# A change to a kernel

A Trainium2 kernel in Tile. Each change is traced through the code before it is run; then its result is given, and at the end why.

## The inputs

From the reference program:

~~~python
D_MODEL = 1024
BATCH = 1
SEQ = 256
DEPTH = 2
N_EVEN = (DEPTH + 1) // 2
N_ODD = DEPTH // 2
GROUP_WIDTH = D_MODEL // 2
RET_HEADS = 4
RET_HEAD_DIM = GROUP_WIDTH // RET_HEADS
RET_W = RET_HEADS * RET_HEAD_DIM
RET_THETA = 10000.0
DIFF_HEADS = 4
DIFF_HEAD_DIM = GROUP_WIDTH // (2 * DIFF_HEADS)
DIFF_V_DIM = 2 * DIFF_HEAD_DIM
DIFF_QK_W = 2 * DIFF_HEADS * DIFF_HEAD_DIM
DIFF_V_W = DIFF_HEADS * DIFF_V_DIM
ROPE_THETA = 500000.0
DIFF_ROT_DIM = DIFF_HEAD_DIM // 4
MLA_HEADS = 4
MLA_Q_RANK = 256
MLA_KV_RANK = 128
MLA_NOPE = 64
MLA_ROPE = 32
MLA_V = GROUP_WIDTH // MLA_HEADS
GLA_HEADS = 4
GLA_K_DIM = GROUP_WIDTH // 2 // GLA_HEADS
GLA_V_DIM = GROUP_WIDTH // GLA_HEADS
GLA_K_W = GLA_HEADS * GLA_K_DIM
GLA_V_W = GLA_HEADS * GLA_V_DIM
GLA_GATE_RANK = 16
GLA_TAU = 16.0
CHUNK = 64
Q_BLOCK = 128
N_GROUPS = 4
EXPERTS_PER_GROUP = 8
N_EXPERTS = N_GROUPS * EXPERTS_PER_GROUP
TOP_K_IN_GROUP = 2
D_EXPERT = 512
MOE_BLOCK = 128
ALPHA = (2.0 * DEPTH) ** 0.25
def setup_inputs(seed=0):
    out = dict(first_inputs(seed))
    for name, value in second_inputs(seed + 1).items():
        if name != "x":
            out[name + "_2"] = value
    return out
def setup_inputs(seed=0):
    import zlib
    import numpy as np
    out = dict(_drawn_inputs(seed))
    spreads = {}
    factors = {'ev_lk1': 6.237,
     'ev_lq2': 6.317,
     'ev_lk2': 2.933,
     'ev_subln': 8.0,
     'od_q_norm': 8.0,
     'od_w_uq': 3.669,
     'od_kv_norm': 8.0,
     'od_gla_w2_f': 4.565,
     'od_gla_w2_b': 4.024,
     'od_gla_norm': 8.0,
     'moe_b_grp': 8.0,
     'moe_b_exp': 8.0,
     'pool_scale_2': 8.0,
     'hgrn_norm_g_2': 8.0}
    for name, (base, spread) in spreads.items():
        noise = np.random.default_rng([zlib.crc32(name.encode()), seed]).standard_normal(out[name].shape)
        drawn = base * np.exp(spread * noise) if base else spread * noise
        out[name] = __import__('jax').numpy.asarray(drawn.astype(out[name].dtype))
    for name, factor in factors.items():
        out[name] = (out[name] * factor).astype(out[name].dtype)
    return out
~~~

## The kernel

This version passes the check below. Parts that the changes do not touch are left out, as marked.

~~~python
import math
from contextlib import ExitStack, contextmanager
import numpy as np
import concourse.bass as bass
import concourse.tile as tile
from concourse import mybir
F32 = mybir.dt.float32
F32R = mybir.dt.float32r
I32 = mybir.dt.int32
U32 = mybir.dt.uint32
AF = mybir.ActivationFunctionType
ALU = mybir.AluOpType
# ... lines 13 to 15 left out
P = 128
T = 256
D = 1024
KC = D // P
# ... lines 20 to 24 left out
EPS_RMS = 1e-6
NO_SYNC = mybir.DependencyInfo(mybir.DependencyClass.NoSync, mybir.DependencyReason.DATA)
QUARTERS = [(0, 0), (0, 1), (1, 0), (1, 1)]
HALVES = [(0, 0), (1, 0), (0, 1), (1, 1)]
class Net:
# ... lines 30 to 35 left out
        self.sb = pool("sb", 2)
        self.wk = pool("wk", 3)
        self.sm = pool("sm", 2)
        self.ps = pool("ps", 4, space=PSUM)
        self.acc = pool("acc", 1, space=PSUM)
# ... lines 41 to 44 left out
        self.seq, self.ahead, self.early, self.ready, self.last = [], [], [], [], {}
        self.turn, self.slots = 0, []
        self.pairs, self.late, self.ep = 0, [], None
    def constants(self):
# ... lines 49 to 61 left out
        self.half = self.cp.tile([P, 1], F32, name="half")
# ... lines 63 to 70 left out
    def phase(self, slots=""):
        with ExitStack() as es:
            pool = lambda name, bufs: es.enter_context(self.tc.tile_pool(name=self.nm(name), bufs=bufs, reuse_waits="tile"))
# ... lines 74 to 81 left out
        self.turn, self.slots = 0, []
    def nm(self, s):
        self.n += 1
        return f"{s}_{self.n}"
    def load(self, src):
        slots = self.slots or [(self.ring, "w")]
# ... lines 88 to 122 left out
    def split(self, src, n=2048, late=False):
        nc = self.nc
        hi = self.wk.tile([P, 2048], F32R, tag="wh", name=self.nm("wh"))
        lo = self.wk.tile([P, 2048], F32R, tag="wl", name=self.nm("wl"))
# ... lines 127 to 140 left out
        for _ in range(n):
# ... lines 142 to 177 left out
    def new_mT(self):
        return [self.wk.tile([P, KC, T], F32R, tag=t, name=self.nm("mT")) for t in ("wh", "wl")]
    def put_T(self, src, blk, k0, xT):
        nc = self.nc
        pt = self.ps.tile([P, 4, P], F32, tag="ps", name=self.nm("pt"))
# ... lines 183 to 197 left out
    def turned(self, out, src, j):
        self.nc.tensor.matmul(out, src, self.ident, is_transpose=True, start=j == 0, stop=False, skip_group_check=True)
    def residual(self, acc, xf, pieces=QUARTERS):
        for blk, h in pieces:
            for j in range(4):
                self.turned(acc[blk][h][:, j * P:j * P + P], xf[blk][h][:, j], j)
    def keep_busy(self, bank, n, any=None):
        bank = bank.rearrange("p a b -> p (a b)") if len(bank.shape) == 3 else bank
        for _ in range(n):
            self.nc.tensor.matmul(bank, self.zero, self.any if any is None else any, start=True, stop=True)
    def new_xf(self):
        return self.sb.tile([P, 4, P], F32, tag="xf", name=self.nm("xf"), bufs=4)
    def norm(self, acc, ln, parts, out=None, plan=None, order=QUARTERS, first=None, idle=0):
        nc, sm = self.nc, self.sm
        V, S, G = nc.vector, nc.scalar, nc.gpsimd
        z = [self.sb.tile([P, 2, 512], F32, tag="n", name=self.nm("n")) for _ in range(2)]
        gain, offset = ln if out is not None else (ln, self.offset[1])
        tile = lambda sh, name: sm.tile([P] + sh, F32, tag=name, name=self.nm(name))
        st, mv = ([tile(sh, n) for _ in range(2)] for sh, n in (([2, 6], "bn"), ([2], "mv")))
        rs = {}
        xf = [[None] * 2 for _ in range(2)]
        pts = {}
        def bn(blk, h):
            V.bn_stats(st[blk][:, h], acc[blk][h])
        def root(blk):
            V.bn_aggr(mv[blk], st[blk])
            rs[blk] = self.root(mv[blk][:, 1:2], EPS_LN / ALPHA ** 2)
        def gained(blk, h):
            V.scalar_tensor_tensor(z[blk][:, h], acc[blk][h], mv[blk][:, 0:1], gain[h], ALU.subtract, ALU.mult)
        def scaled(blk, h):
            S.activation(z[blk][:, h], z[blk][:, h], AF.Copy, scale=rs[blk])
        def last(blk, h):
            V.scalar_tensor_tensor(z[blk][:, h], z[blk][:, h], rs[blk], offset[:, h], ALU.mult, ALU.add)
            (S if h else nc.sync).dma_start(out[blk * P:(blk + 1) * P, h * 512:(h + 1) * 512], z[blk][:, h])
        def busy(blk, h, n):
            pts[blk, h] = self.bank([4, P])
            self.keep_busy(pts[blk, h], n)
        def turn(blk, h):
            if (blk, h) not in pts:
                pts[blk, h] = self.bank([4, P])
            for j in range(4):
                self.turned(pts[blk, h][:, j], z[blk][:, h, j * P:(j + 1) * P], j)
            nc.tensor.matmul(pts[blk, h], offset, self.pick[:, 4 * h:4 * h + 4].unsqueeze(2).to_broadcast([P, 4, P]),
                             start=False, stop=True, skip_group_check=True)
        def whole(blk, h, eng=S):
            xf[blk][h] = self.new_xf()
            return eng.copy(xf[blk][h], pts[blk, h]) if eng is S else V.tensor_copy(xf[blk][h], pts[blk, h])
        def hi(blk, h):
            S.copy(xT[0][:, 4 * h:4 * h + 4, blk * P:(blk + 1) * P], pts[blk, h])
        def lo(blk, h):
            dh, dl = (x[:, 4 * h:4 * h + 4, blk * P:(blk + 1) * P] for x in xT)
            return V.tensor_tensor(dl, pts[blk, h], dh.bitcast(F32), ALU.subtract)
        with self.tc.manual_schedule():
# ... lines 251 to 283 left out
            turn(0, 0)
            scaled(0, 1)
            turn(0, 1)
            if plan:
# ... lines 288 to 290 left out
                plan(xf, turn, whole)
# ... lines 292 to 297 left out
            for h in range(2):
                hi(0, h)
                lo(0, h)
# ... lines 301 to 306 left out
            turn(1, 0)
            turn(1, 1)
            for h in range(2):
                first(xT, 0, h, pairs[2], True)
            for h in range(2):
                hi(1, h)
                b = lo(1, h)
# ... lines 314 to 321 left out
    def ffn(self, pre, ln_i, out=None):
        with self.phase():
# ... lines 324 to 326 left out
            def first(x, blk, h, i, end):
                w0 = [t.rearrange("p (g k f) -> p g k f", g=2, k=KC) for t in self.ready[0]]
                for k in range(4 * h, 4 * h + 4):
                    nc.tensor.matmul(o0[blk], x[i // 2][:, k, blk * P:(blk + 1) * P], w0[i % 2][:, :, k], start=i == k == 0, stop=end and k == KC - 1)
            xf, (xh, _) = pre(first=first)
# ... lines 332 to 336 left out
            def do_down(c, hh, hl, pieces):
# ... lines 338 to 340 left out
                for blk, h in pieces:
                    s = slice((c % 2) * D + h * 512, (c % 2) * D + h * 512 + 512)
                    bs = slice(blk * P, (blk + 1) * P)
                    self.mm3(acc[blk][h], (hh[:, bs], hl[:, bs]), (dh[:, s], dl[:, s]), False, c == NFC - 1, skip_group_check=True)
# ... lines 345 to 347 left out
            def summed(h, bank):
                nc.vector.tensor_reduce(h, bank.rearrange("p i t -> p t i"), AX.X, ALU.add)
            def parted(h):
                hh = self.pb.tile([P, T], F32R, tag="hh", name=self.nm("hh"), bufs=KEPT)
                hl = self.pb.tile([P, T], F32R, tag="hl", name=self.nm("hl"), bufs=KEPT)
                two = nc.scalar.copy(hh, h), nc.vector.tensor_tensor(hl, h, hh.bitcast(F32), ALU.subtract)
# ... lines 354 to 364 left out
            for c in range(1, NFC):
                wh, wl = self.take()
# ... lines 367 to 369 left out
                for g, t in enumerate((sl, h)):
                    ps = self.ps.tile([P, 2, T], F32, tag="ps", name=self.nm("gu"))
                    for k in range(KC):
                        s = slice((g * KC + k) * P, (g * KC + k + 1) * P)
                        nc.tensor.matmul(ps, wh[:, s], x2[:, k], start=k == 0, stop=False, skip_group_check=True)
                        nc.tensor.matmul(ps[:, 0], wl[:, s], xh[:, k], start=False, stop=k == KC - 1, skip_group_check=True)
# ... lines 376 to 378 left out
                    if c == 1 and g == 0:
                        pt = self.bank([T])
                        for blk in range(2):
                            nc.tensor.transpose(pt[:, blk * P:(blk + 1) * P], h0[:, blk * P:(blk + 1) * P], self.ident)
                        done.append((0, *parted(pt)))
                nc.vector.scalar_tensor_tensor(h, sl, 0.5 / ALPHA, h, ALU.mult, ALU.mult)
                done.append((c, *parted(h)))
# ... lines 386 to 402 left out
    def router_weights(self, wr, br):
        nc = self.nc
        w = self.ep.tile([P, KC * 40], F32, tag="wr", name=self.nm("wr"), bufs=1)
        nc.sync.dma_start(w, wr)
        bb = self.ep.tile([P, 40], F32, tag="br", name=self.nm("br"), bufs=1)
        nc.sync.dma_start(bb, br.to_broadcast([P, 40]))
        return w, bb
    def router(self, w):
# ... lines 411 to 413 left out
        L, M, R, G = tile([40], "L"), tile([32], "M", F32R), tile([32], "R"), tile([32], "G")
        cnt = sm.tile([1, 32], F32, tag="r_cnt", name=self.nm("cnt"))
        b = {}
        def logits(xf, blk, h):
            if blk == h == 0:
                bank = self.acc.tile([P, 512], F32, tag="a00", name=self.nm("pl"))
                b["pl"] = bank[:, 0:80].rearrange("p (b e) -> p b e", b=2)
                b["pr"] = bank[:, 80:176].rearrange("p (b e) -> p b e", b=3)
            for k in range(4 * h, 4 * h + 4):
                nc.tensor.matmul(b["pl"][:, blk], xf[blk][h][:, k % 4], w[:, 40 * k:40 * k + 40], start=k == 0, stop=k == KC - 1)
# ... lines 424 to 430 left out
        def choose():
            nc.vector.tensor_tensor(L, b["pl"], bb.unsqueeze(1).to_broadcast([P, 2, 40]), ALU.add)
            b["gm"], gi = top(L[:, :, 0:8], "g")
            V = tile([32], "V")
            nc.vector.tensor_tensor(V, self.igrp.unsqueeze(1).to_broadcast([P, 2, 32]), gi[:, :, 0:1].to_broadcast([P, 2, 32]), ALU.not_equal)
            nc.vector.scalar_tensor_tensor(V, V, -3.0e38, L[:, :, 8:40], ALU.mult, ALU.add)
            b["em"], ei = top(V, "e")
# ... lines 438 to 455 left out
        def odds():
            gm, em = b["gm"], b["em"]
            d, ge = b["d"], b["ge"] = tile([1], "d"), tile([4], "ge")
            nc.vector.tensor_tensor(ge, L[:, :, 0:4], gm[:, :, 0:1].to_broadcast([P, 2, 4]), ALU.subtract)
            nc.vector.tensor_tensor(d, em[:, :, 1:2], em[:, :, 0:1], ALU.subtract)
# ... lines 461 to 484 left out
    def turn_x(self, xf, blk, h):
        pt = self.bank([512])
        for j in range(4):
            self.nc.tensor.transpose(pt[:, j * P:(j + 1) * P], xf[blk][h][:, j], self.ident)
        return pt.rearrange("p (q k) -> p k q", k=KC)
    def gather_mm(self, pg, S, xr, q, start, stop):
        per = pg.shape[1]
        for j in range(per):
            for i, v in enumerate(xr):
                for b in range(2):
                    self.nc.tensor.matmul(pg[:, j], v[:, b, q * per + j], S[:, b], start=start and j + i + b == 0,
                                          stop=stop and i == len(xr) - 1 and b == 1, skip_group_check=True)
    def gather_out(self, pg, xg, q):
        per = pg.shape[1]
        dst = xg[:, q * per:(q + 1) * per]
        if q % 2:
# ... lines 501 to 510 stand in the diff
        pt = self.ps.tile([P, 2 * P + n], F32, tag="ps", name=self.nm("pst"))
        for b in range(2):
            nc.tensor.transpose(pt[:, b * P:(b + 1) * P], S[:, b], self.ident)
        for b in range(2):
            nc.tensor.matmul(pt[:, 2 * P:2 * P + n], S[:, b], gcol[:, b], start=b == 0, stop=b == 1)
        maps = []
        for i in range(n):
            ST = self.pb.tile([P, 2, P], F32R, tag="ST", name=self.nm("ST"), bufs=3)
            gs = self.pb.tile([P, 1], F32, tag="gs", name=self.nm("gs"), bufs=3)
# ... lines 520 to 525 left out
            maps.append((ST, gs))
        return maps
    def expert_in(self, pu, i, xg, ws):
        for half, w in enumerate(ws):
            for k in range(4):
                for j in range(2):
                    self.nc.tensor.matmul(pu[64 * j:64 * j + 64, i], xg[:, 4 * half + k], w[k][:, 256 * j:256 * j + 256],
                                          start=half + k == 0, stop=half == 1 and k == 3)
    def expert_act(self, pu):
# ... lines 535 to 541 stand in the diff
        ph = self.ps.tile([P, 2, P], F32, tag="ps", name=self.nm("ph"))
        for c in range(2):
            nc.tensor.transpose(ph[:, c], h.rearrange("p (f c) -> p c f", c=2)[:, c], self.ident)
        hT = self.pb.tile([P, 2, P], F32, tag="hT", name=self.nm("hT"), bufs=1)
        nc.scalar.copy(hT, ph)
        return hT
    def expert_down(self, hT, wd, gs, plain=False):
        nc = self.nc
        py = self.ps.tile([P, 512], F32, tag="ps", name=self.nm("py"))
# ... lines 551 to 555 left out
        if plain:
            yh, yl = (self.pb.tile([P, 512], F32R, tag=f"y{i}", name=self.nm("y"), bufs=1) for i in range(2))
            nc.scalar.activation(yh, py, AF.Copy, scale=gs)
            nc.vector.scalar_tensor_tensor(yl, py, gs, yh.bitcast(F32), ALU.mult, ALU.subtract)
            return yh, yl
        ys = []
        for jj in range(2):
            r, o = (slice(64 * i, 64 * i + 64) for i in (jj, 1 - jj))
            y = self.pb.tile([P, 512], F32R, tag=f"y{jj}", name=self.nm("y"), bufs=1)
            nc.scalar.activation(y[r], py[r], AF.Copy, scale=gs[r])
            nc.vector.scalar_tensor_tensor(y[o], py[r], gs[r], y[r].bitcast(F32), ALU.mult, ALU.subtract)
            ys.append(y)
        return ys
    def combine(self, acc, ST, ys, which=QUARTERS):
        for b, j in which:
            self.nc.tensor.matmul(acc[b][j], ST[:, b], ys[j], start=False, stop=False, skip_group_check=True)
    def combine_last(self, acc, ST, y, b):
        for i, v in enumerate(y):
            for j in range(2):
                r = slice(64 * j, 64 * j + 64)
                self.nc.tensor.matmul(acc[b][j], ST[r, b], v[r], start=False, stop=i == 1, skip_group_check=True)
# ... lines 577 to 591 left out
    def parted_tiles(self, tag):
        if tag == "h":
            return [self.wk.tile([P, 2048], F32R, tag="wh", name=self.nm("w")).bitcast(F32)]
        if tag == "n":
            return [self.sb.tile([P, 2, 512], F32, tag="n", name=self.nm("w")).rearrange("p a b -> p (a b)") for _ in range(2)]
        return [self.new_xf().rearrange("p a b -> p (a b)") for _ in range(4)]
    def load_early(self, tiles, router, *w):
        if not self.early:
            self.routes = self.router_weights(*router)
        for c in tiles:
            t = [self.shared_tile()] if c == "e" else self.x_halves()
            for t in t:
                self.early.append(self.load_tiles(self.expert_stream(*w)[3][1 + len(self.early)], [t]))
    def share_tile(self, n):
        self.lasting = ExitStack()
        self.ep = self.lasting.enter_context(self.tc.tile_pool(name=self.nm("ep"), bufs=n, reuse_waits="tile"))
# ... lines 608 to 613 left out
    def moe(self, slots, pre, *a):
        with self.phase(slots):
            f = self._moe(pre, *a)
        self.free_tile()
        return f
    def _moe(self, pre, wg, wu, wd, ln_i):
        nc, tc = self.nc, self.tc
        E = wg.shape[0]
        vg, vu, vd, stream = self.expert_stream(wg, wu, wd)
        loaded, self.early = self.early, []
        self.turn = len(loaded)
        first = stream[0]
# ... lines 626 to 633 stand in the diff
                else:
# ... lines 635 to 641 stand in the diff
                nc.vector.tensor_tensor(S[:, b], self.iota1.unsqueeze(1).to_broadcast([P, 4, 64]),
                                        R[:, b, e0:e0 + 4].unsqueeze(2).to_broadcast([P, 4, 64]), ALU.is_equal)
            return S
        def xg_tile():
            t = self.wk.tile([P, 2048], F32R, tag="wh", name=self.nm("xg"))
# ... lines 647 to 666 stand in the diff
                turn(1, h)
            whole(1, 0)
            whole(1, 1, V)
            pt[0, 0] = self.turn_x(xf, 0, 0)
            logits(xf, 1, 0)
            logits(xf, 1, 1)
            raw(0, 0)
# ... lines 674 to 686 stand in the diff
            self.residual(acc, xf, QUARTERS[3:])
            count()
            xg = b0["xg"] = xg_tile()
            for g in range(2):
# ... lines 691 to 703 stand in the diff
            with tc.If(total > 0):
                ov = [self.sb.tile([P, 2, 512], F32, tag="n", name=self.nm("ov")) for _ in range(2)]
                for t in ov:
                    nc.vector.memset(t, 0.0)
                ow = self.wk.tile([P, 2048], F32R, tag="wh", name=self.nm("ow")).bitcast(F32)
                with tc.For_i(0, E, 1) as e:
                    n_e = nc.values_load(nbi[0:1, bass.ds(e, 1)], min_val=0, max_val=3)
                    with tc.For_i(0, n_e, 1) as b:
                        rb = self.pb.tile([P, 2], F32, tag="orb", name=self.nm("orb"))
                        bv = self.pb.tile([P, 1], F32, tag="obv", name=self.nm("obv"))
                        gc = self.pb.tile([P, 2, 1], F32, tag="ogc", name=self.nm("ogc"))
                        nc.vector.tensor_copy(rb, R[:, :, bass.ds(e, 1)])
                        nc.vector.tensor_copy(gc, G[:, :, bass.ds(e, 1)])
# ... lines 717 to 723 stand in the diff
                        self.gather(oS[:, :, 0], 64, xr, ox, 0)
                        (ST, gs), = self.slot_map(flat(oS).bitcast(F32), gc)
                        def again(v, k):
                            for i in range(2):
                                src = v[bass.ds(e, 1), :, 4 * i:4 * i + 4] if k == 4 else v[bass.ds(e, 1), i]
                                nc.scalar.dma_start(ow.rearrange("p (k f) -> p k f", k=k), src.rearrange("o p k f -> (o p) k f"))
                                yield self.quarters(ow)
                        pu = self.bank([2, 256])
                        for i, v in enumerate((vg, vu)):
                            self.expert_in(pu, i, ox, again(v, 4))
                        hT = self.expert_turn(self.expert_act(pu)[0])
                        y = self.expert_down(hT, again(vd, 2), gs)
                        for i in range(2):
                            for j in range(2):
                                po = self.bank([512])
                                nc.tensor.matmul(po, ST[:, i], y[j], start=True, stop=True)
                                nc.vector.tensor_tensor(ov[i][:, j], ov[i][:, j], po, ALU.add)
                for i in range(2):
                    for j in range(2):
                        nc.tensor.matmul(acc[i][j], self.ident, ov[i][:, j], start=False, stop=False, skip_group_check=True)
# ... lines 744 to 746 left out
        fetch(3)
        acc, R, S, xg, G, nbi = (b0[k] for k in ("acc", "R", "S", "xg", "G", "nbi"))
        nxt, pend = None, None
        for e in range(E):
            fetch(6 - len(loaded))
            ws = [loaded.pop(0) for _ in range(6)]
            if e == E - 1:
                self.slots = []
                self.prepare(True)
                ln = self.load_gain(ln_i)
            i = e % 4
            if i == 0 and nxt:
# ... lines 759 to 772 stand in the diff
                    maps = self.slot_map(flat(S[:, :, i:i + 2]).bitcast(F32), G[:, :, e:e + 2], last)
# ... lines 774 to 787 stand in the diff
                hT = self.expert_turn(h)
                for f in then:
                    f()
                pend = ST, self.expert_down(hT, ws[4:6], gs, e == E - 1)
                if e == 0:
                    for f in end:
                        f()
        return lambda **k: self.norm(acc, ln, [lambda b=b: self.combine_last(acc, *pend, b) for b in range(2)], idle=12, **k)
# ... lines 796 to 798 left out
    def granule_tok(self, x, k0, outs, first, last, blks=(0, 1), w=None, **k):
        n = outs[0].shape[-1]
        wh, wl = w or self.take()
        for blk in blks:
            bs = slice(blk * P, (blk + 1) * P)
            for j in range(4):
                s = slice(j * n, (j + 1) * n)
                self.mm3(outs[blk], (x[0][:, k0 + j, bs], x[1][:, k0 + j, bs]), (wh[:, s], wl[:, s]),
                         first and j == 0, last and j == 3, **k)
    def granule_feat(self, x, k0, outs, first, last):
        wh, wl = self.take()
        for c in range(4):
            for j in range(4):
                s = slice(j * 512 + c * P, j * 512 + c * P + P)
                self.mm3(outs[c // 2][:, c % 2], (wh[:, s], wl[:, s]), (x[0][:, k0 + j], x[1][:, k0 + j]),
                         first and j == 0 and c % 2 == 0, last and j == 3, skip_group_check=True)
    def first_slab(self, pre, n=512, whole=False):
        self.pairs = 1
        o = [t[:, :n] for t in self.pair()]
        def first(x, blk, h, i, end, ks=range(4)):
            for k in () if h else ks:
                w = self.ready[k // 4][i % 2]
                j = k % 4 * n
                self.nc.tensor.matmul(o[blk], x[i // 2][:, k, blk * P:(blk + 1) * P], w[:, j:j + n], start=i == k == 0, stop=end and k == KC - 1)
        xf, x = pre(first=first)
        for _ in range(1 + whole):
# ... lines 825 to 838 left out
    def out_proj(self, mT, ks, acc, ends=None, late=True, both=False):
        skip = dict(skip_group_check=True)
# ... lines 841 to 854 left out
    def bank(self, shape):
        return self.ps.tile([P] + shape, F32, tag="ps", name=self.nm("ps"))
# ... lines 857 to 868 left out
    def mean_square_scale(self, z, heads, width, eps, center):
# ... lines 870 to 872 left out
        for blk in range(2):
            for h in range(heads):
                st = sm.tile([P, 6], F32, tag="mss", name=self.nm("mss"), bufs=4)
# ... lines 876 to 883 left out
    def softmax_parts(self, s, scale):
# ... lines 885 to 887 left out
        e = self.pb.tile([P, 2, T], F32, tag="sme", name=self.nm("sme"), bufs=4)
# ... lines 889 to 895 left out
    def transpose_p(self, p):
        nc = self.nc
        pt = self.bank([2, T])
# ... lines 899 to 904 left out
    def rope_tok(self, z, cs, heads, half, eng=None):
        eng = eng or self.nc.gpsimd
        t = self.pb.tile([P, 4, heads, half], F32, tag="rope", name=self.nm("rope"), bufs=1)
        for b in range(2):
            x1, x2 = z[:, b, :, 0:half], z[:, b, :, half:2 * half]
            c = cs[:, 0, b].unsqueeze(1).to_broadcast([P, heads, half])
            s = cs[:, 1, b].unsqueeze(1).to_broadcast([P, heads, half])
            t = self.pb.tile([P, 4, heads, half], F32, tag="rope", name=self.nm("rope"), bufs=1)
            for i, (u, v) in enumerate(((x1, c), (x2, s), (x2, c), (x1, s))):
                eng.tensor_tensor(t[:, i], u, v, ALU.mult)
            eng.tensor_tensor(x1, t[:, 0], t[:, 1], ALU.subtract)
# ... lines 916 to 920 left out
    def _mixer0(self, pre, ln_i, early=lambda t: None):
        nc, A = self.nc, self.A
        pb, p1 = self.pb, self.p1
        xf, x, o = self.first_slab(pre, whole=True)
        new = lambda sh, name: p1.tile([P] + sh, F32, name=self.nm(name))
        e = [self.shared_tile() for _ in range(2)]
# ... lines 927 to 937 left out
        decay = [new([2, T], "decay") for _ in range(4)]
# ... lines 939 to 943 left out
        def decays(last):
# ... lines 945 to 947 left out
            for h in range(4):
                t = pb.tile([P, 2, T], F32, tag="sme", name=self.nm("dtmp"), bufs=4)
# ... lines 950 to 956 left out
        def lam():
# ... lines 958 to 960 left out
            nc.gpsimd.tensor_tensor(nlam, ls[:, 1:2], ls[:, 0:1], ALU.subtract)
# ... lines 962 to 969 left out
        def turn(z, zT):
            for h2 in range(2):
                pt = self.bank([2, T])
# ... lines 973 to 979 left out
        def scores(h):
            e, r = [], []
            for i in range(2):
                rows = slice(64 * i, 64 * i + 64)
                s = self.bank([2, T])
# ... lines 985 to 987 left out
                e.append(ei)
                r.append(ri)
# ... lines 990 to 996 left out
        def values(p, v, o, h):
            if not o:
                o[0] = pb.tile([P, 2, 512], F32, tag="dqk", name=self.nm("o"))
            po = self.bank([2, P])
# ... lines 1001 to 1004 left out
        def diff_norm():
            o = od[0]
            _, rs = self.mean_square_scale([o[:, 0], o[:, 1]], 4, P, EPS_RMS, False)
# ... lines 1008 to 1012 left out
        def rotary(i, o2):
            cb = rot[:, 0].unsqueeze(1).to_broadcast([P, 2, T])
            sb = rot[:, 1].unsqueeze(1).to_broadcast([P, 2, T])
            for c2 in range(2):
                z = qk[:, i, 2 * c2:2 * c2 + 2]
                zs = o2[c2]
                zz = pb.tile([P, 2, T], F32, tag="sme", name=self.nm("zz"), bufs=4)
                nc.vector.tensor_tensor(zz[0:64], zs[64:128], sb[64:128], ALU.mult)
                nc.vector.tensor_tensor(zz[64:128], zs[0:64], sb[0:64], ALU.mult)
                nc.vector.tensor_tensor(z, zs, cb, ALU.mult)
                nc.gpsimd.tensor_tensor(z, z, zz, ALU.add)
        def ret_scores(h):
            st = self.bank([2, T])
            for sb in range(2):
                nc.tensor.matmul(st[:, sb], kT[:, h, sb * P:(sb + 1) * P], qT[:, h], start=True, stop=True)
            rT[h] = pb.tile([P, 2, T], F32, tag="sme", name=self.nm("rpT"), bufs=4)
            nc.vector.scalar_tensor_tensor(rT[h], st, float(RET_SCALE), decay[h], ALU.mult, ALU.mult)
        def ret_norm():
            o = ro[0]
            mean, rs = self.mean_square_scale([o[:, 0], o[:, 1]], 4, P, EPS_LN, True)
            for b in range(2):
                for h in range(4):
                    sl = o[:, b, h * P:(h + 1) * P]
                    nc.vector.tensor_scalar(sl, sl, mean[:, 4 * b + h:4 * b + h + 1], rs[:, 4 * b + h:4 * b + h + 1], ALU.subtract, ALU.mult)
# ... lines 1037 to 1040 left out
        zk = dqk(self.slab(x, [lam, lambda: turn(zq, dT[0])]))
        o = self.slab(x, [lambda: turn(zk, dT[1])])
# ... lines 1043 to 1061 left out
        acc = self.accs()
# ... lines 1063 to 1068 left out
    def decay_consts(self, dirs):
        t = []
        for d in range(dirs):
            t.append(self.p1.tile([P, 512], F32, name=self.nm("cum")))
# ... lines 1073 to 1076 left out
    def decay_sums(self, g, cum, rev):
        out = []
        for b in range(2):
            ps = self.bank([3, P])
            o = 128 * (1 - b)
            self.nc.tensor.matmul(ps, g[b], cum[:, o:o + 384], start=True, stop=True)
            out.append((ps[:, 0:1], ps[:, 1:3]) if b == 0 else (ps[:, 1:2], ps[:, 0:3:2]))
        return out
    def decay_factors(self, g, cum, qT, kT, rev, scale, most, lim):
        nc, pb = self.nc, self.pb
        sums = self.decay_sums(g, cum, rev)
        mid = pb.tile([P, T], F32, tag="mid", name=self.nm("mid"))
        e = pb.tile([P, 4, T], F32, tag="dfe", name=self.nm("dfe"), bufs=1)
# ... lines 1090 to 1102 left out
        lo, hi = (qT, kT) if rev else (kT, qT)
# ... lines 1104 to 1135 left out
        pt = self.ps.tile([1, P], F32, tag="ps", name=self.nm("dop"))
# ... lines 1137 to 1142 left out
    def decay_exact(self, n, g, cum, qT, kT, rev, scale, heads):
        nc, tc, pb = self.nc, self.tc, self.pb
# ... lines 1145 to 1148 left out
        SF = []
        for _ in heads:
            SF.append(pb.tile([P, 2, T], F32, tag="sme", name=self.nm("sf"), bufs=4))
# ... lines 1152 to 1183 left out
        for (_, PT), sf in zip(heads, SF):
# ... lines 1185 to 1189 left out
    def _mixer1(self, pre, ln_i, early=lambda t: None):
        nc, A = self.nc, self.A
        pb, p1 = self.pb, self.p1
# ... lines 1193 to 1234 left out
        def latents():
            _, rq = self.mean_square_scale([c[:, b, 0:256] for b in range(2)], 1, 256, EPS_RMS, False)
            _, rk = self.mean_square_scale([c[:, b, 256:384] for b in range(2)], 1, 128, EPS_RMS, False)
# ... lines 1238 to 1259 left out
        def turn(i, z):
# ... lines 1261 to 1325 left out
        acc = self.accs()
# ... lines 1327 to 1386 left out
    def _mixer2(self, pre, layer, ln_i):
        nc, A = self.nc, self.A
        pb, p1 = self.pb, self.p1
# ... lines 1390 to 1424 left out
        def gates(o2):
            for c2 in range(2):
                hs = slice(2 * c2, 2 * c2 + 2)
                z, out = o2[c2], lf[:, hs]
                t = pb.tile([P, 2, T], F32, tag="sme", name=self.nm("lsf"), bufs=4)
# ... lines 1430 to 1432 left out
                nc.vector.scalar_tensor_tensor(out, z, 0.0, t, ALU.min, ALU.subtract)
# ... lines 1434 to 1446 left out
        def turn_gates(b):
            pt = self.bank([512])
# ... lines 1449 to 1462 left out
        def means(gi):
            pp = self.bank([T])
            gs = slice(gi * P, (gi + 1) * P)
            nc.tensor.matmul(pp[:, 0:144], u[:, 0, gs], band[:, gi, 0:144], start=True, stop=False, skip_group_check=True)
            nc.tensor.matmul(pp[:, 128:256], u[:, 1, gs], band[:, gi, 144:272], start=False, stop=True, skip_group_check=True)
            pls[gi] = pb.tile([P, T], F32, tag="pl", name=self.nm("pl"))
            self.evac(pls[gi], pp, gi)
        def mapped(gi):
            py = self.bank([T])
            nc.tensor.matmul(py, pw[:, gi], pls[gi], start=True, stop=True)
            nc.scalar.activation(mT[0][:, gi], py, AF.Copy, scale=psc[:, gi:gi + 1])
            nc.vector.scalar_tensor_tensor(mT[1][:, gi], py, psc[:, gi:gi + 1], mT[0][:, gi].bitcast(F32), ALU.mult, ALU.subtract)
# ... lines 1475 to 1495 left out
        acc = self.accs()
        self.residual(acc, xf, QUARTERS[2:] + QUARTERS[:2] if self.pairs == 0 else QUARTERS)
        mT = [self.p2.tile([P, KC, T], F32R, name=self.nm("mT")) for _ in range(2)]
        means(0), means(1), decay(3), mapped(0), means(2), mapped(1), means(3), mapped(2), mapped(3)
        skip = dict(skip_group_check=True)
# ... lines 1501 to 1515 left out
    def start(self, src):
        def pre(first):
            nc = self.nc
            xT = self.new_xT()
            x = [self.sb.tile([P, 2, 512], F32, tag="n", name=self.nm("x")) for _ in range(2)]
            xf = [[None] * 2 for _ in range(2)]
            pts = {}
            halves = [slice(0, 1024), slice(1024, 2048)]
            with self.tc.manual_schedule():
                def load_x(blk, h, eng=nc.sync):
                    eng.dma_start(x[blk][:, h], src[blk * P:(blk + 1) * P, h * 512:(h + 1) * 512])
                def turn(blk, h):
                    pt = pts[blk, h] = self.bank([4, P])
                    for j in range(4):
                        nc.tensor.transpose(pt[:, j], x[blk][:, h, j * P:(j + 1) * P], self.ident)
                def x_parts(h):
                    dst = [[t[:, 4 * h:4 * h + 4, blk * P:(blk + 1) * P] for t in xT] for blk in range(2)]
                    for blk in range(2):
                        nc.scalar.copy(dst[blk][0], pts[blk, h])
                    for blk in range(2):
                        nc.vector.tensor_tensor(dst[blk][1], pts[blk, h], dst[blk][0].bitcast(F32), ALU.subtract)
# ... lines 1537 to 1539 left out
                def w_parts(i, c):
                    hi, lo = self.ready[i]
                    nc.scalar.copy(hi[:, c], w[i][:, c])
                    nc.vector.tensor_tensor(lo[:, c], w[i][:, c], hi[:, c].bitcast(F32), ALU.subtract)
                def whole(blk, h):
                    xf[blk][h] = self.new_xf()
                    nc.scalar.copy(xf[blk][h], pts[blk, h])
                g = [self.seq.pop(0) for _ in range(2)]
                w = [self.ring.tile([P, 2048], F32, tag="w", name=self.nm("w")) for _ in range(2)]
# ... lines 1549 to 1556 left out
                for _ in range(2):
                    self.ready.append([self.wk.tile([P, 2048], F32R, tag=t, name=self.nm(t)) for t in ("wh", "wl")])
# ... lines 1559 to 1562 left out
                turn(0, 0)
                turn(1, 0)
# ... lines 1565 to 1569 left out
                turn(0, 1)
                turn(1, 1)
# ... lines 1572 to 1611 left out
def pack_ffn(inp, l, k):
    c = np.ascontiguousarray
    g, u, d = (np.asarray(inp[f"ffn{k}_{n}_2"])[l] for n in ("gate", "up", "down"))
    gu = np.stack([w.reshape(KC, P, NFC, P).transpose(2, 1, 0, 3) for w in (g, u)], 2)
# ... lines 1616 to 1619 left out
    same, up = r // 64 == i // 64, i >= 64
# ... lines 1621 to 1630 left out
def pool_bands():
    r, t = np.arange(T)[:, None], np.arange(T)[None, :]
    out = []
    for w in (2, 4, 8, 16):
        m = ((r <= t) & (r > t - w)) / np.minimum(t + 1, w).astype(np.float32) - (r == t)
        out.append(np.concatenate([m[0:P, 0:144], m[P:T, P:T]], 1))
# ... lines 1637 to 1691 left out
def pack_router(wg, bg, we, be):
    w = np.concatenate([wg, np.zeros((D, 4), np.float32), we], 1)
    b = np.concatenate([bg, np.full(4, -3.0e38, np.float32), be])
    return np.ascontiguousarray(w.reshape(KC, P, 40).transpose(1, 0, 2).reshape(P, KC * 40)), b[None]
# ... lines 1696 to 1719 left out
def network(tc, A, out):
    with ExitStack() as es:
        n = Net(tc, es, A)
        es.enter_context(tc.manual_schedule(engines={SP}))
        mixers = [seq_mixer0(A["ev_in"], A["ev_out"]), seq_mixer1(A["od_in0"], A["od_in"], A["od_out"])]
        for l in range(2):
            n.seq += mixers[l] + [None]
        for l in range(2):
            n.seq += seq_ffn(A[f"s_gu{l}1"], A[f"s_dn{l}1"]) + seq_mixer2(A[f"s_in{l}"], A[f"s_out{l}"]) + seq_ffn(A[f"s_gu{l}2"], A[f"s_dn{l}2"])
        x = n.start(A["x"])
        for l in range(2):
# ... lines 1731 to 1737 stand in the diff
            x = n.ffn(x, 6 + 3 * l, out if l else None)
def kernel(**inputs):
    import concourse.bacc as bacc
    from concourse.bass_utils import run_bass_kernel_spmd
    nc = bacc.Bacc("TRN2", target_bir_lowering=False, num_devices=1, dynamic_dma_scratch_size=256)
    arrays, A = {}, {}
    for name, v in pack(inputs).items():
# ... lines 1745 to 1751 left out
~~~

## The check

Each version is built for the chip and then run in the instruction-level simulator with its race detector on. The run must end, and the outputs must be finite and agree with the reference within bounds. A version can fail by a data race, a semaphore race, a deadlock, NaN or inf, wrong values, a read of memory that it has not written, or a refusal by the build. The simulator fills memory that was never written with NaN and refuses most reads of bytes that still belong to an earlier tile. Tile gives a tile its slot at its first write; tiles of one tag take their slots in the order in which the code first writes them, while other ready work may be reordered; a deadlock over slots is found when the kernel is built.

## Change 1, to the kernel above

~~~diff
--- before.py
+++ after.py
@@ -501,10 +501,10 @@
             self.nc.vector.tensor_copy(dst, pg)
         else:
             self.nc.scalar.copy(dst, pg)
-    def gather(self, S, n, xr, xg, q, s=0):
-        pg = self.bank([512 // n, n])
+    def gather(self, S, n, xr, xg, q):
+        pg = self.bank([2 if n > 64 else 8, n])
         self.gather_mm(pg, S, xr, q, True, True)
-        self.gather_out(pg[:, :, s:], xg[:, :, s:], q)
+        self.gather_out(pg, xg, q)
     def slot_map(self, S, gcol, h=None):
         nc = self.nc
         n = gcol.shape[-1]
@@ -535,7 +535,7 @@
         nc = self.nc
         sl = self.pb.tile([P, 256], F32, tag="sl", name=self.nm("sl"), bufs=1)
         nc.scalar.activation(sl, pu[:, 0], AF.Silu)
-        h = self.pb.tile([P, 256], F32, tag="h", name=self.nm("h"))
+        h = self.pb.tile([P, 256], F32, tag="h", name=self.nm("h"), bufs=1)
         return h, nc.vector.tensor_tensor(h, sl, pu[:, 1], ALU.mult)
     def expert_turn(self, h):
         nc = self.nc
@@ -626,8 +626,8 @@
         del stream[:1 + self.turn]
         def fetch(n):
             for _ in range(min(n, len(stream))):
-                if len(stream) <= 6 * (E - 9):
-                    self.turn += next(i for i in range(len(self.slots)) if self.slots[(self.turn + i) % len(self.slots)][0])
+                if len(stream) <= 6 * (E - 8) and self.turn % len(self.slots) >= len(self.slots) - 5:
+                    self.turn += -self.turn % len(self.slots)
                 pool, tag = self.slots[self.turn % len(self.slots)]
                 if pool:
                     loaded.append(self.quarters(self.load(stream.pop(0))))
@@ -635,7 +635,6 @@
                     self.turn += 1
                     loaded.append(self.load_tiles(stream.pop(0), self.parted_tiles(tag)))
         w = self.routes
-        fetch(len(self.slots) - 3 - self.turn)
         def one_hot(e0, R):
             S = self.pb.tile([P, 2, 4, 64], F32R, tag="S", name=self.nm("S"))
             for b in range(2):
@@ -647,20 +646,15 @@
             return t.bitcast(F32).rearrange("p (k s) -> p k s", k=KC)
         flat = lambda S: S.rearrange("p b e s -> p b (e s)")
         logits, choose, rank, ranked, count, odds, gates, more = self.router(w)
-        xr = [self.wk.tile([P, 2, KC, P], F32R, tag="wl", name=self.nm("xr")) for _ in range(2)]
+        x_tile = lambda: self.wk.tile([P, 2, KC, P], F32R, tag="wl", name=self.nm("xr"))
+        x0, xr = x_tile().bitcast(F32), []
+        fetch(len(self.slots) - 3 - self.turn)
         AC, V = nc.scalar, nc.vector
         b0 = {}
         def plan(xf, turn, whole):
-            half = lambda t, h: t[:, :, 64 * h:64 * h + 64]
             def raw(blk, h):
-                if h == 0:
-                    x0.append(self.sb.tile([P, 2, 512], F32, tag="n", name=self.nm("x0")).rearrange("p a b -> p (a b)").rearrange("p (k f) -> p k f", k=KC))
-                AC.copy(half(x0[blk], h), pt[blk, h])
-            def hi(blk):
-                AC.copy(xr[0][:, blk], x0[blk])
-            def lo(blk):
-                V.tensor_tensor(xr[1][:, blk], x0[blk], xr[0][:, blk].bitcast(F32), ALU.subtract)
-            pt, x0 = {}, []
+                AC.copy(x0[:, blk, :, 64 * h:64 * h + 64], pt[blk, h])
+            pt = {}
             for h in range(2):
                 whole(0, h)
                 logits(xf, 0, h)
@@ -674,13 +668,11 @@
             for q in QUARTERS[1:]:
                 pt[q] = self.turn_x(xf, *q)
                 raw(*q)
-            hi(0)
             choose()
             acc = b0["acc"] = self.accs()
             self.residual(acc, xf, QUARTERS[1:3])
             R = b0["R"] = rank()
             odds()
-            hi(1)
             ranked()
             S0 = self.pb.tile([P, 2, 64], F32, tag="sl", name=self.nm("S0"), bufs=1)
             V.tensor_tensor(S0, self.iota1.unsqueeze(1).to_broadcast([P, 2, 64]), R[:, :, 0:1].to_broadcast([P, 2, 64]), ALU.is_equal)
@@ -691,13 +683,11 @@
                 pg = self.bank([4, 64])
                 for k in range(4):
                     for b in range(2):
-                        nc.tensor.matmul(pg[:, k], x0[b][:, 4 * g + k], S0[:, b], start=k + b == 0, stop=b == 1, skip_group_check=True)
+                        nc.tensor.matmul(pg[:, k], x0[:, b, 4 * g + k], S0[:, b], start=k + b == 0, stop=b == 1, skip_group_check=True)
                 (V.tensor_copy if g else AC.copy)(xg[:, 4 * g:4 * g + 4, 0:64], pg)
             self.residual(acc, xf, QUARTERS[:1])
             b0["S"] = one_hot(0, R)
             b0["G"] = gates()
-            for blk in range(2):
-                lo(blk)
             b0["nbi"] = more()
         def overflow():
             total = nc.values_load(nbi[0:1, 32:33], min_val=0, max_val=96)
@@ -717,7 +707,7 @@
                         nc.vector.tensor_copy(bv, self.iota1[:, bass.ds(b, 1)])
                         nc.vector.tensor_scalar(bv, bv, 64.0, None, ALU.mult)
                         nc.vector.tensor_scalar(rb, rb, bv, None, ALU.subtract)
-                        oS = self.pb.tile([P, 2, 2, 64], F32R, tag="S", name=self.nm("S"))
+                        oS = self.pb.tile([P, 2, 2, 64], F32R, tag="oS", name=self.nm("oS"), bufs=1)
                         for i in range(2):
                             nc.vector.tensor_scalar(oS[:, i], self.iota1.unsqueeze(1).to_broadcast([P, 2, 64]), rb[:, i:i + 1], None, ALU.is_equal)
                         ox = self.pb.tile([P, KC, 64], F32, tag="y0", name=self.nm("oxg"), bufs=1)
@@ -759,14 +749,18 @@
                 S, xg = nxt
             x_e = xg[:, :, 64 * i:64 * i + 64]
             with tc.manual_schedule(engines={PE}):
+                if e == 17:
+                    self.combine(acc, *pend)
+                    pend = None
+                    overflow()
                 pu = self.bank([2, 256])
                 self.expert_in(pu, 0, x_e, ws[0:2])
                 self.expert_in(pu, 1, x_e, ws[2:4])
                 h, last = self.expert_act(pu)
-                if e == E - 3:
-                    self.combine(acc, *pend)
-                    pend = None
-                    overflow()
+                if e == 8:
+                    xr += [x_tile() for _ in range(2)]
+                    AC.copy(xr[0], x0)
+                    V.tensor_tensor(xr[1], x0, xr[0].bitcast(F32), ALU.subtract)
                 if i == 0:
                     nxt = (one_hot(e + 4, R), xg_tile()) if e + 4 < E else None
                 if i % 2 == 0:
@@ -774,14 +768,15 @@
                 ST, gs = maps[i % 2]
                 ahead, then = [], []
                 if nxt:
-                    ahead.append(lambda: self.gather(flat(nxt[0]), 256, xr, nxt[1], i))
+                    ahead.append(lambda: self.gather(flat(nxt[0]), 256, xr, nxt[1], i) if e > 8 else
+                                 self.gather(flat(nxt[0]).bitcast(F32), 256, [x0], nxt[1], i))
                 if pend:
                     add = [lambda q=q: self.combine(acc, *pend, [q]) for q in QUARTERS]
                     n = 1 if nxt else 2
                     ahead += add[:n]
                     then += add[n:]
                 if e == 0:
-                    three = [lambda q=q: self.gather(flat(S), 256, xr, xg, q, 64) for q in range(4)]
+                    three = [lambda q=q: self.gather(flat(S)[:, :, 64:].bitcast(F32), 192, [x0], xg[:, :, 64:], q) for q in range(4)]
                     ahead, then, end = three[:1], three[1:2], three[2:] + ahead
                 for f in ahead:
                     f()
@@ -1731,7 +1726,7 @@
             w = [A[f"moe_{k}"][l] for k in ("gate", "up", "down")]
             r = A[f"moe_r{l}"], A[f"moe_b{l}"]
             x = (n.mixer1 if l else n.mixer0)(x, 2 * l, lambda t: n.load_early(t, r, *w))
-            x = n.moe("eexxmmmmmmmrrrrrrwhfn" if l else "eeeeeooxxorrrrrrowhfn", x, *w, 2 * l + 1)
+            x = n.moe("eexxmmmmmmmrrrrrrwwhnf" if l else "eeeeeooxxorrrrrrowwhnf", x, *w, 2 * l + 1)
         for l in range(2):
             x = n.ffn(x, 4 + 3 * l)
             x = n.mixer2(x, l, 5 + 3 * l)
~~~

### Trace

**Step 1. The hunks.**
- `gather`: loses `s`; bank is `[2, n]` for n above 64, else `[8, 64]`.
- `expert_act`: tag `h` becomes `bufs=1`.
- `fetch`: the skip rule now skips the last five slots once `len(stream) <= 144`.
- First `fetch(len(slots)-3-turn)` moves below `x_tile`.
- `x0`: one `wl` tile instead of two `n` tiles; `xr` starts empty; `hi`/`lo` go.
- Overflow one-hot: own tag `oS`, `bufs=1`.
- Loop: `overflow()` moves from e=29 to e=17, before `pu`; `xr` is filled at e=8; gathers up to e=8 use `[x0]` in fp32.
- Slot strings: `...whfn` becomes `...wwhnf`.

**Step 2. `gather` shapes.** For n=256 the bank is 2·256·4 = 2048 bytes, one bank. For n=192 it is 1536 bytes, columns 0–191 and 192–383. For n=64 it is 2048 bytes, `per`=8, q=0 only. With n=192, `xg[:, :, 64:]` is `[P,8,192]`, `dst` is `[P,2,192]`, and q=0..3 covers k=0..7. `start` is set only at j=i=b=0; that clears the bank's bits, so j=1 overwrites at first touch and adds at b=1. The Trainium skill's PSUM page states exactly this clearing over the whole 2 KiB bank. With `[x0]`, `len(xr)-1` is 0, so `stop` lands on b=1. The shapes and flags agree.

**Step 3. Operand types and layout.** `x0` is `[P,2,KC,P]` seen as F32. `raw` writes `x0[:, blk, :, 64h:64h+64]`, `[P,8,64]`, from `turn_x`'s `[P,8,64]`. Two halves and two blocks fill all 2048 words by the four `raw` calls, before the first gather into `xg`. `gather_mm` reads `v[:, b, k]`, `[P,128]`, in that layout; S is bitcast to F32 as well, so both operands are fp32. Removed names: `hi`, `lo` and `half` are used in no remaining line of `plan`; `x0[:, b, 4 * g + k]` replaces the old list index.

**Step 4. Is `xr` read before it is written?** At e=0..8 the lambda takes `[x0]`, since `e > 8` is false. The gather held back in `end` at e=0 also runs in that iteration, with e=0 and i=0. At e=8, `xr += [...]` extends the same list that `overflow` closes over; `AC.copy(xr[0], x0)` and the subtraction write all of both tiles. The first reader is e=9, the second e=17. Tile's tracking orders PE after those writes, so this question is answered by `if e == 8:`.

**Step 5. Slots of `wl` (3).** Order of the x tiles: x0 in `plan`, then xr0, xr1 at e=8. x0 is live during the copies, so these tiles need three slots at once, against two before. Who else could hold one? The printed users are `split` and `new_mT`; `prepare(True)` comes at e=31, after the last xr gather at e=27. `mT` of the mixer precedes `plan`. `parted_tiles` uses `wh`, `n` and `xf`. The other slots' pools are left out; no printed line puts them in `wl`. Three fit on what is printed.

**Step 6. The fetch cycle.** Both strings have 22 letters: 2+2+7+6+2+3 and 5+2+2+1+6+1+2+3. Tile 0 is special, tile t sits at turn t−1. The first fetch stops at turn 19, leaving h, n, f; `fetch(3)` loads tiles 20, 21, 22. The second cycle gives h, n, f tiles 42, 43, 44, all of expert 7. The skip needs 192−t ≤ 144, so t ≥ 48, turn 47, position 3. At turn 61, position 17, `self.turn += -self.turn % 22` gives 66. So after expert 7 nothing goes to w, h, n, f. `self.slots` becomes empty only at e=31, after that trip's fetch.

**Step 7. Slots of `wh` (3), with overflow earlier.** At e=17, xg16 and xg20 are both live, where at e=29 only one was. Does `ow` find a slot? First writes: xg0, tile 0, tile 20, xg4 (e=0), xg8 (e=4), tile 42 (e=7), xg12 (e=8), xg16 (e=12), xg20 (e=16), `ow` (e=17), xg24 (e=20). At e=4, xg0 and tile 20 have had their last readers at e=3. At e=7, xg4, xg8 and tile 42 make three. At e=8, xg4 and tile 42 are done. At e=17 two are live and `ow` takes the third; it ends with the `If`, before xg24. The new skip rule is what frees it.

**Step 8. Other tags inside `overflow` at e=17.** `n`: tile 43 ended at expert 7, so both `ov` tiles fit. `y0`: `self.combine(acc, *pend)` precedes, reading expert 16's y, so `ox` can have it. `ST`/`gs` (3): only expert 17's remains from the maps of e=16, and `slot_map` with one column adds one. `S`: both S16 and S20 are live, so a shared tag would be short; the separate `oS` avoids it. `h`: the old order held the loop's `h` across overflow, needing two; now expert 17's `expert_act` comes after, so one suffices. Elsewhere `expert_turn(h)` reads h before the next trip's PE work.

**Step 9. Waits across the `If`.** SP's loads before it reach tile 107, of expert 17. The slots they reuse belonged to experts of about a cycle earlier, whose PE work precedes the `If`. No circular wait appears. After `pend = None`, `if pend:` skips e=17's adds, so expert 16 is not added twice; accumulation goes on with `start=False`.

**Step 10. Early DMA waits and space.** Tile 21 in `n` waits only for the norm's `z`, since x0 has left that tag; tile 22 waits for the four `xf`, last read by the residual in `plan`. Neither needs work that waits for expert 3's weights. Space: `oS` adds 2·2·64·4 = 1024 bytes; `h` drops at least one copy of 1024, since the old overflow needed two. There is no growth.

**Step 11. Weighing.** No fault was followed to a failure. The riskiest access is the third `wl` tile at e=8, closed on the printed users because splits return only at e=31; next is `ow` at e=17, closed by the skip of the last five slots. The residual doubt is an unseen holder of `wl`, which would appear as a slot deadlock. The forecast is that the version passes.

Verdict before the run: it passes the check (chance of passing: 80 in 100).

### Result

The version passed the check. It also gave the right result on a Trainium2 chip.

## Why change 1 passed

A near version deadlocked:

~~~text
DeadlockException: Deadlock detected!
Tile S_611_3289 (needed by I-3237, BassTileConditionalBlock from kernel.py::694) is waiting for a slot of tag 'S' of pool 'pb_230' (bufs=2); all of that tag's slots are held by S_513_2732, S_584_3113.
If the tiles on a line above must be live at the same time, raise bufs= for their tag or give some of them another tag.
  line 1743, in kernel: with tile.TileContext(nc) as tc:
~~~

From that version to this one:

~~~diff
--- before.py
+++ after.py
@@ -536,5 +536,5 @@
         sl = self.pb.tile([P, 256], F32, tag="sl", name=self.nm("sl"), bufs=1)
         nc.scalar.activation(sl, pu[:, 0], AF.Silu)
-        h = self.pb.tile([P, 256], F32, tag="h", name=self.nm("h"))
+        h = self.pb.tile([P, 256], F32, tag="h", name=self.nm("h"), bufs=1)
         return h, nc.vector.tensor_tensor(h, sl, pu[:, 1], ALU.mult)
     def expert_turn(self, h):
@@ -708,5 +708,5 @@
                         nc.vector.tensor_scalar(bv, bv, 64.0, None, ALU.mult)
                         nc.vector.tensor_scalar(rb, rb, bv, None, ALU.subtract)
-                        oS = self.pb.tile([P, 2, 2, 64], F32R, tag="S", name=self.nm("S"))
+                        oS = self.pb.tile([P, 2, 2, 64], F32R, tag="oS", name=self.nm("oS"), bufs=1)
                         for i in range(2):
                             nc.vector.tensor_scalar(oS[:, i], self.iota1.unsqueeze(1).to_broadcast([P, 2, 64]), rb[:, i:i + 1], None, ALU.is_equal)
@@ -750,4 +750,8 @@
             x_e = xg[:, :, 64 * i:64 * i + 64]
             with tc.manual_schedule(engines={PE}):
+                if e == 17:
+                    self.combine(acc, *pend)
+                    pend = None
+                    overflow()
                 pu = self.bank([2, 256])
                 self.expert_in(pu, 0, x_e, ws[0:2])
@@ -758,8 +762,4 @@
                     AC.copy(xr[0], x0)
                     V.tensor_tensor(xr[1], x0, xr[0].bitcast(F32), ALU.subtract)
-                if e == 17:
-                    self.combine(acc, *pend)
-                    pend = None
-                    overflow()
                 if i == 0:
                     nxt = (one_hot(e + 4, R), xg_tile()) if e + 4 < E else None
~~~

The riskiest place is the one-hot tile inside `overflow()`, now called at `e == 17`. By then `nxt = (one_hot(e + 4, R), xg_tile())` has run at e=16. The one-hot for experts 16 to 19 is still needed by `slot_map` at e=18, and the one for experts 20 to 23 is already written. Both hold tag `S`.

The near version's message shows the result of a third request: `S_611_3289`, needed by a `BassTileConditionalBlock`, waits for tag `S` of `pb_230` (bufs=2), held by `S_513_2732` and `S_584_3113`. The message gives ids only; these are likely the e=12 and e=16 calls' tiles. The `If` block, scheduled as one unit, cannot start, and the readers that would free a slot come after it.

The line that prevents this is `oS = self.pb.tile([P, 2, 2, 64], F32R, tag="oS", name=self.nm("oS"), bufs=1)`. It asks nothing of tag `S`.

In the kernel before the change `oS` also used tag `S`, but `overflow()` ran at `E - 3`, e=29. At e=28 `if e + 4 < E else None` made no next tile, so only one `S` was live.

The deciding rule, two slots for three live tiles, is stated by the message.

The trace in hindsight. Step 8 decided it: "both S16 and S20 are live, so a shared tag would be short", which the near version's message confirms.

Step 4 is false at "the second e=17": with `if nxt`, gathers read `xr` at every e from 9 to 27, so the second reader is e=10. Its conclusion stands.

Step 5 is false at "The printed users are `split` and `new_mT`": `start` also writes `wl` tiles into `self.ready`. Its `pre` does so when `first_slab` calls it in the first mixer, ahead of any `x_tile`.

Step 7 is false at "The new skip rule is what frees it": the old rule, `if len(stream) <= 6 * (E - 9):`, already passed over the slots without a pool, which are those of `parted_tiles`, from tile 54 on. The third cycle's h would have come after that, so the old rule kept `wh` free at e=17 as well. The count of `wh` stands.

Steps 5, 6 and 7 rest partly on left-out lines: the slots' pools, `new_xT`, where `turn` advances in `load`, and where `pre` runs. The pass settles the doubt about an unseen `wl` holder causing a build deadlock.

To carry over. When a conditional block is moved earlier in a software-pipelined loop, count for each tag it allocates the loop's tiles live at the new place, the prefetched next one included, against that tag's bufs.
